# A change to a kernel

A Trainium2 kernel in Tile for eight cores. Each change is traced through the code before it is run; then its result is given, and at the end why.

## The inputs

From the reference program:

~~~python
D_MODEL = 1024
BATCH = 1
SEQ = 512
DEPTH = 2
N_EVEN = (DEPTH + 1) // 2
N_ODD = DEPTH // 2
D_A = D_MODEL // 2
D_B = D_MODEL // 2
CONV_A = 31
CONV_B = 3
D_IN_EVEN = 2 * D_A + 3 * D_B
D_RNN = D_MODEL
RNN_BLOCK = 256
RNN_HEADS = D_RNN // RNN_BLOCK
CONV_C = 4
LRU_C = 8.0
N_EXPERTS = 16
N_EXPERT_GROUPS = 4
EXPERTS_PER_GROUP = N_EXPERTS // N_EXPERT_GROUPS
TOP_K = 2
D_EXPERT = D_MODEL
MOE_BLOCK = 128
LN_EPS = 1e-5
ALPHA = (2.0 * DEPTH) ** 0.25
BETA = (8.0 * DEPTH) ** -0.25
kernel_name = "hybrid_conformer_shortconv_rglru_grouped_moe_deepnorm"
_drawn_inputs = setup_float32
def setup_float32(seed: int = 0) -> dict:
    key = jax.random.key(0)
    ks = jax.random.split(key, 26)
    nrm = lambda k, shape, s: jax.random.normal(k, shape, jnp.float32) * s
    a0 = jax.random.uniform(ks[19], (N_ODD, D_RNN), jnp.float32, 0.9, 0.999)
    s0 = a0 ** (1.0 / LRU_C)
    lam = jnp.log(s0) - jnp.log1p(-s0)
    return {
        "x": nrm(ks[0], (BATCH, SEQ, D_MODEL), 1.0),
        "ln1_g": 1.0 + nrm(ks[1], (DEPTH, D_MODEL), 0.02),
        "ln1_b": nrm(ks[2], (DEPTH, D_MODEL), 0.02),
        "ln2_g": 1.0 + nrm(ks[3], (DEPTH, D_MODEL), 0.02),
        "ln2_b": nrm(ks[4], (DEPTH, D_MODEL), 0.02),
        "even_w_in": nrm(ks[5], (N_EVEN, D_MODEL, D_IN_EVEN), D_MODEL ** -0.5),
        "even_a_dw": nrm(ks[6], (N_EVEN, CONV_A, D_A), CONV_A ** -0.5),
        "even_a_dw_b": nrm(ks[7], (N_EVEN, D_A), 0.02),
        "even_a_ln_g": 1.0 + nrm(ks[8], (N_EVEN, D_A), 0.02),
        "even_a_ln_b": nrm(ks[9], (N_EVEN, D_A), 0.02),
        "even_b_dw": nrm(ks[10], (N_EVEN, CONV_B, D_B), CONV_B ** -0.5),
        "even_w_out": nrm(ks[11], (N_EVEN, D_A + D_B, D_MODEL), BETA * (D_A + D_B) ** -0.5),
        "odd_w_in": nrm(ks[12], (N_ODD, D_MODEL, 2 * D_RNN), D_MODEL ** -0.5),
        "odd_c_dw": nrm(ks[13], (N_ODD, CONV_C, D_RNN), CONV_C ** -0.5),
        "odd_c_dw_b": nrm(ks[14], (N_ODD, D_RNN), 0.02),
        "odd_w_gate_a": nrm(ks[15], (N_ODD, RNN_HEADS, RNN_BLOCK, RNN_BLOCK), RNN_BLOCK ** -0.5),
        "odd_b_gate_a": nrm(ks[16], (N_ODD, RNN_HEADS, RNN_BLOCK), 0.02),
        "odd_w_gate_x": nrm(ks[17], (N_ODD, RNN_HEADS, RNN_BLOCK, RNN_BLOCK), RNN_BLOCK ** -0.5),
        "odd_b_gate_x": nrm(ks[18], (N_ODD, RNN_HEADS, RNN_BLOCK), 0.02),
        "odd_lam": lam,
        "odd_w_out": nrm(ks[20], (N_ODD, D_RNN, D_MODEL), BETA * D_RNN ** -0.5),
        "w_router": nrm(ks[21], (D_MODEL, N_EXPERTS), D_MODEL ** -0.5),
        "b_router": nrm(ks[22], (N_EXPERTS,), 0.01),
        "moe_w1": nrm(ks[23], (DEPTH, N_EXPERTS, D_MODEL, D_EXPERT), D_MODEL ** -0.5),
        "moe_w3": nrm(ks[24], (DEPTH, N_EXPERTS, D_MODEL, D_EXPERT), D_MODEL ** -0.5),
        "moe_w2": nrm(ks[25], (DEPTH, N_EXPERTS, D_EXPERT, D_MODEL), BETA * D_EXPERT ** -0.5),
    }
def setup_float32(seed=0):
    import zlib
    import numpy as np
    out = dict(_drawn_inputs(seed))
    spreads = {}
    factors = {'even_a_ln_g': 3.03, 'even_a_ln_b': 4.335, 'odd_b_gate_a': 32.962, 'odd_b_gate_x': 8.0}
    for name, (base, spread) in spreads.items():
        noise = np.random.default_rng([zlib.crc32(name.encode()), seed]).standard_normal(out[name].shape)
        drawn = base * np.exp(spread * noise) if base else spread * noise
        out[name] = __import__('jax').numpy.asarray(drawn.astype(out[name].dtype))
    for name, factor in factors.items():
        out[name] = (out[name] * factor).astype(out[name].dtype)
    return out
def setup_inputs():
    return {k: jnp.asarray(v).astype(jnp.bfloat16) for k, v in setup_float32(0).items()}
~~~

## The kernel

This version passes the check below.

~~~python
import numpy as np
import ml_dtypes
import concourse.bass as bass
from concourse import mybir
BF = mybir.dt.bfloat16
F32 = mybir.dt.float32
AF = mybir.ActivationFunctionType
ALU = mybir.AluOpType
AX = mybir.AxisListType
GROUP = [list(range(8))]
ALPHA = float((2.0 * 2) ** 0.25)
EPS = 1e-5
P = 128
CAP = 128
IN_W = 289
W0 = 67
OWN = 64
def input_shard_spec():
    c = ("core_a", "core_b", "hbm")
    g = ("core_a", "core_b")
    return {
        "even_a_dw": (None, None, g),
        "even_a_dw_b": (None, g),
        "even_b_dw": (None, None, g),
        "moe_w1": (None, c, None, None),
        "moe_w3": (None, c, None, None),
        "moe_w2": (None, c, None, None),
    }
def _tables():
    eye = np.eye(P, dtype=np.float32)
    tri = (np.arange(P)[:, None] < np.arange(P)[None, :]).astype(np.float32)
    iota = np.broadcast_to(np.arange(P, dtype=np.float32)[None, :], (P, P))
    one = np.ones((P, P), np.float32)
    consts = np.concatenate([eye, 0.5 * eye, one, one / 1024.0, one / 512.0, tri, iota], axis=1)
    core = np.zeros((8, P, 16), np.float32)
    for c in range(8):
        core[c, :, 9] = c % 2
        if c > 0:
            core[c, :, c - 1] = 1.0
            core[c, :, 8] = 1.0
    bf = ml_dtypes.bfloat16
    block = np.zeros((24, 24, 64), np.float32)
    for r in range(24):
        block[r, r, :] = 1.0
    return consts.astype(bf), block.reshape(24, 1536).astype(bf), core.reshape(8 * P, 16)
def kernel(tc, ins, outs):
    from contextlib import ExitStack
    nc = tc.nc
    with ExitStack() as ctx:
        ctx.enter_context(tc.manual_schedule())
        _body(ctx, tc, nc, ins, outs[0])
def _body(ctx, tc, nc, ins, out):
    pool = ctx.enter_context(tc.sbuf_pool(name="one", bufs=1))
    wpool = ctx.enter_context(tc.sbuf_pool(name="w", bufs=11))
    fpool = ctx.enter_context(tc.sbuf_pool(name="f", bufs=12))
    bpool = ctx.enter_context(tc.sbuf_pool(name="b", bufs=7))
    spool = ctx.enter_context(tc.sbuf_pool(name="s", bufs=2))
    pspool = ctx.enter_context(tc.psum_pool(name="ps", bufs=4))
    fxpool = ctx.enter_context(tc.psum_pool(name="fx", bufs=1))
    fx = [fxpool.tile([P, 512], F32, name="fx%d" % i) for i in range(4)]
    for i in range(4):
        nc.vector.memset(fx[i][:], 0.0)
    def ps(shape=(P, 512), dt=F32):
        return pspool.tile(list(shape), dt, tag="ps", name="ps")
    def ft(shape=(P, 8, W0), dt=F32):
        return fpool.tile(list(shape), dt, tag="f", name="ft")
    def bt(shape=(P, 8, W0)):
        return bpool.tile(list(shape), BF, tag="b", name="bt")
    def small(shape, dt=F32, tag=None):
        return spool.tile(list(shape), dt, tag=tag or "s%d" % int(np.prod(shape[1:])), name="sm")
    def bc(ap, shape, axis=1):
        return ap.unsqueeze(axis).to_broadcast(list(shape))
    consts_np, block_np, core_np = _tables()
    consts_d = nc.inline_tensor(consts_np, name="consts_tab")
    block_d = nc.inline_tensor(block_np, name="block_tab")
    core_d = nc.inline_tensor(core_np, name="core_tab")
    x = ins["x"]
    xw_all = wpool.tile([P, 4, 1024], BF, tag="w", name="xw")
    xw, xw2 = xw_all[:, 0:3], xw_all[:, 3]
    winA = wpool.tile([P, 4, 8, P], BF, tag="w", name="winA")
    diagA = wpool.tile([P, 31, P], BF, tag="w", name="diagA")
    xT = wpool.tile([P, 8, IN_W], BF, tag="w", name="xT")
    winB = spool.tile([P, 8, P], BF, tag="mine", name="winB")
    coret = pool.tile([P, 16], F32, name="coret")
    consts = pool.tile([P, 7 * P], BF, name="consts")
    prm = pool.tile([P, P], BF, name="prm")
    adw = pool.tile([P, P], BF, name="adw")
    nc.sync.dma_start(out=adw[0:31, :], in_=ins["even_a_dw"][0])
    nc.scalar.dma_start(out=consts[:], in_=consts_d[:, :])
    ident, half, ones, ones1k, ones512, tri, iota = (consts[:, i * P:(i + 1) * P] for i in range(7))
    nc.sync.dma_start(out=adw[31:34, :], in_=ins["even_b_dw"][0])
    nc.sync.dma_start(out=adw[34:35, :], in_=ins["even_a_dw_b"][:, :])
    sp_pid = nc.sync.partition_id()
    sp_g, sp_h = sp_pid // 2, sp_pid % 2
    act_pid = nc.scalar.partition_id()
    dve_pid = nc.vector.partition_id()
    dve_h, own_h = dve_pid % 2, dve_pid // 4
    wo0 = [wpool.tile([P, 8, 512], BF, tag="w", name="wo0%d" % h) for h in range(2)]
    wo0_d = ins["even_w_out"][0].rearrange("(k p) n -> p k n", p=P)
    nc.sync.dma_start(out=wo0[0][:, 0:3], in_=wo0_d[:, 0:3, 0:512])
    nc.sync.dma_start(out=xw[:, 1, :], in_=x[0, bass.ds(sp_h * 256, P), :])
    nc.sync.dma_start(out=xw[:, 2, :], in_=x[0, bass.ds(sp_h * 256 + P, P), :])
    nc.sync.dma_start(out=xw[64:128, 0, :], in_=x[0, bass.ds(((sp_h + 1) % 2) * 256 + 192, 64), :])
    nc.scalar.dma_start(out=coret[:], in_=core_d[bass.ds(act_pid * P, P), :])
    win0 = ins["even_w_in"][0].rearrange("(k p) n -> p k n", p=P)
    wsec = {}
    for i, (nm, c0) in enumerate((("ag", 512), ("av", 0), ("bc", 1536), ("bx", 2048), ("bb", 1024))):
        wsec[nm] = winA[:, i] if i < 4 else winB[:]
        nc.sync.dma_start(out=wsec[nm], in_=win0[:, :, bass.ds(sp_g * P + c0, P)])
    nc.sync.dma_start(out=xw2[64:128, :], in_=x[0, bass.ds(sp_pid * 64, 64), :])
    nc.sync.dma_start(out=xw2[0:64, :], in_=x[0, bass.ds(((sp_pid + 7) % 8) * 64, 64), :])
    row = 0
    prow = {}
    for nm in ("even_a_ln_g", "even_a_ln_b", "ln1_g", "ln1_b", "ln2_g", "ln2_b", "odd_lam"):
        n = int(np.prod(ins[nm].shape)) // P
        prow[nm] = row
        nc.gpsimd.dma_start(out=prm[row:row + n, :], in_=ins[nm][:, :].rearrange("l (k p) -> (l k) p", p=P))
        row += n
    prow["odd_c_dw"] = row
    nc.gpsimd.dma_start(out=prm[row:row + 32, :], in_=ins["odd_c_dw"][0].rearrange("t (k p) -> (t k) p", p=P))
    row += 32
    wr = pool.tile([P, 8, 16], BF, name="wr")
    nc.gpsimd.dma_start(out=wr[:], in_=ins["w_router"][:, :].rearrange("(k p) n -> p k n", p=P))
    brow = pool.tile([P, 16], BF, name="brow")
    nc.vector.memset(brow[:], 0.0)
    nc.gpsimd.dma_start(out=brow[0:1, :], in_=ins["b_router"][:].rearrange("(o n) -> o n", o=1))
    bias8 = pool.tile([24, P], BF, name="bias8")
    nc.gpsimd.dma_start(out=bias8[0:8, :], in_=ins["odd_c_dw_b"][:, :].rearrange("o (k p) -> (o k) p", p=P))
    nc.gpsimd.dma_start(out=bias8[8:16, :], in_=ins["odd_b_gate_a"][0].rearrange("h (k p) -> (h k) p", p=P))
    nc.gpsimd.dma_start(out=bias8[16:24, :], in_=ins["odd_b_gate_x"][0].rearrange("h (k p) -> (h k) p", p=P))
    block = pool.tile([24, 1536], BF, name="block")
    nc.gpsimd.dma_start(out=block[:], in_=block_d[:, :])
    epst = pool.tile([P, 2], F32, name="epst")
    nc.vector.memset(epst[:, 0:1], EPS)
    nc.vector.memset(epst[:, 1:2], 1e-30)
    dmy = pool.tile([P, 2], F32, name="dmy")
    nc.vector.memset(dmy[:], 1.0)
    def table(fn):
        nc.scalar.activation(dmy[:, 0:1], dmy[:, 1:2], fn)
    def warm(n):
        for _ in range(n):
            nc.tensor.matmul(fx[3][:, 0:P], lhsT=ident, rhs=ident, start=True, stop=True)
    table(AF.Tanh)
    NSLOT = 11
    pending = []
    state = {"free": NSLOT, "tiles": {}}
    def plan(key, src, c0):
        pending.append((key, src, c0))
    def pump(n, gate=False):
        for _ in range(min(n, len(pending))):
            key, src, c0 = pending.pop(0)
            state["free"] -= 1
            assert state["free"] >= 0
            if src is None:
                t = wpool.tile([P, 16, 256], BF, tag="w", name="wg")
                for o in (0, 8):
                    if gate:
                        nc.gpsimd.memset(t[0:1, o, 0:1], 0.0)
                nc.sync.dma_start(out=t[:, 0:8, :], in_=ins["odd_w_gate_a"][0].rearrange("h (k p) j -> p (h k) j", p=P))
                nc.sync.dma_start(out=t[:, 8:16, :], in_=ins["odd_w_gate_x"][0].rearrange("h (k p) j -> p (h k) j", p=P))
            else:
                t = wpool.tile([P, 8, 512], BF, tag="w", name="wt")
                if gate:
                    nc.gpsimd.memset(t[0:1, 0, 0:1], 0.0)
                nc.sync.dma_start(out=t[:], in_=src.rearrange("(k p) n -> p k n", p=P)[:, :, c0:c0 + 512])
            state["tiles"][key] = t
    def wget(key):
        return state["tiles"][key]
    def wfree(n):
        state["free"] += n
    def plan_moe(l):
        for e in range(2):
            w1, w3, w2 = (ins[n][l, e] for n in ("moe_w1", "moe_w3", "moe_w2"))
            for h in range(2):
                plan((l, e, "w1", h), w1, h * 512)
                plan((l, e, "w3", h), w3, h * 512)
            for h in range(2):
                plan((l, e, "w2", h), w2, h * 512)
    state["free"] -= 6
    nc.sync.dma_start(out=wo0[0][:, 3:8], in_=wo0_d[:, 3:8, 0:512])
    nc.sync.dma_start(out=wo0[1][:], in_=wo0_d[:, :, 512:1024])
    for h in range(2):
        state["tiles"][("wo0", h)] = wo0[h]
    plan_moe(0)
    win1 = ins["odd_w_in"][0]
    for h in range(2):
        plan(("wx", h), win1, 1024 + h * 512)
    plan("wg", None, 0)
    for h in range(2):
        plan(("wy", h), win1, h * 512)
    for h in range(2):
        plan(("wo1", h), ins["odd_w_out"][0], h * 512)
    plan_moe(1)
    prmT = pool.tile([P, P], F32, name="prmT")
    adwT = pool.tile([P, 35], F32, name="adwT")
    pt = ps((P, 35))
    nc.tensor.matmul(pt[:], lhsT=adw[0:35, :], rhs=ident[0:35, 0:35], start=True, stop=True)
    nc.vector.tensor_copy(adwT[:], pt[:])
    diagB = pool.tile([P, 3, P], BF, name="diagB")
    for k in range(3):
        nc.vector.tensor_scalar(diagB[:, k, :], ident, scalar1=adwT[:, 31 + k:32 + k], scalar2=None, op0=ALU.mult)
    identm = pool.tile([P, P], BF, name="identm")
    for k in range(31):
        col = adwT[:, k:k + 1]
        if k % 3 == 2:
            nc.scalar.activation(diagA[:, k, :], half, AF.Copy, scale=col)
        else:
            nc.vector.tensor_scalar(diagA[:, k, :], half, scalar1=col, scalar2=None, op0=ALU.mult)
    nc.vector.tensor_scalar(identm[:], ident, scalar1=coret[:, 9:10], scalar2=None, op0=ALU.mult)
    def pcol(nm, i):
        return prmT[:, prow[nm] + i:prow[nm] + i + 1]
    def load_prmT():
        pt2 = ps((P, row))
        nc.tensor.matmul(pt2[:], lhsT=prm[0:row, :], rhs=ident[0:row, 0:row], start=True, stop=True)
        nc.vector.tensor_copy(prmT[:, 0:row], pt2[:])
    diagC = pool.tile([P, 32, P], BF, name="diagC")
    def build_diagC():
        for i in range(32):
            nc.gpsimd.tensor_scalar(diagC[:, i, :], ident, scalar1=pcol("odd_c_dw", i), scalar2=None, op0=ALU.mult)
    spl = pool.tile([P, 8], F32, name="spl")
    def softplus():
        lamc = prmT[:, prow["odd_lam"]:prow["odd_lam"] + 8]
        s0, s1 = small((P, 8), tag="sp0"), small((P, 8), tag="sp1")
        nc.vector.tensor_scalar(s0[:], lamc, scalar1=-1.0, scalar2=None, op0=ALU.mult)
        nc.vector.tensor_tensor(s1[:], s0[:], lamc, op=ALU.max)
        nc.vector.tensor_scalar(s0[:], s0[:], scalar1=0.0, scalar2=None, op0=ALU.max)
        nc.scalar.activation(s1[:], s1[:], AF.Exp, scale=-1.0)
        nc.scalar.activation(s1[:], s1[:], AF.Ln, bias=1.0)
        nc.vector.tensor_tensor(spl[:], s0[:], s1[:], op=ALU.add)
        nc.vector.tensor_scalar(spl[:], spl[:], scalar1=-4.0, scalar2=None, op0=ALU.mult)
    def stats_tail(pm, n):
        mean = small((P, n), tag="st0")
        nc.vector.tensor_copy(mean[:], pm[:, 0, :])
        msq = small((P, n), tag="st1")
        nc.vector.tensor_tensor(msq[:], mean[:], mean[:], op=ALU.mult)
        var = small((P, n), tag="st2")
        nc.vector.scalar_tensor_tensor(var[:], in0=pm[:, 1, :], scalar=EPS, in1=msq[:], op0=ALU.add, op1=ALU.subtract)
        rstd = small((P, n), tag="st4")
        nc.scalar.activation(rstd[:], var[:], AF.Abs_reciprocal_sqrt)
        return mean, rstd
    def normalize(z, y, pm, nk, n):
        mean, rstd = stats_tail(pm, n)
        nc.vector.tensor_tensor(z[:], y[:], bc(mean[:], (P, nk, n)), op=ALU.subtract)
        return rstd
    def layer_norm(xb, halves, off, n, poff, g, b, l, then, dt=F32, after=lambda h, o: None):
        y, ysq, ybf = ft((P, 8, n)), bt((P, 8, n)), bt((P, 8, n))
        pm = ps((P, 2, n))
        sls = [slice(h * 4, h * 4 + 4) for h in range(2)]
        warm(8)
        for h, sl in enumerate(sls):
            nc.vector.scalar_tensor_tensor(y[:, sl, :], in0=xb[:, sl, off:off + n], scalar=ALPHA,
                                           in1=halves[h][:, :, poff:poff + n], op0=ALU.mult, op1=ALU.add)
            nc.scalar.activation(ysq[:, sl, :], y[:, sl, :], AF.Square)
            nc.vector.tensor_copy(ybf[:, sl, :], y[:, sl, :])
        for r, src in enumerate((ybf, ysq)):
            for k in range(8):
                nc.tensor.matmul(pm[:, r, :], lhsT=ones1k, rhs=src[:, k, :], start=(k == 0), stop=(k == 7))
        warm(48)
        z, o = ft((P, 8, n)), ft((P, 8, n), dt)
        rstd = normalize(z, y, pm, 8, n)
        then()
        for h, sl in enumerate(sls):
            nc.vector.tensor_tensor(z[:, sl, :], z[:, sl, :], bc(rstd[:], (P, 4, n)), op=ALU.mult)
            for k in range(h * 4, h * 4 + 4):
                gg, bb = pcol(g, l * 8 + k), pcol(b, l * 8 + k)
                if k in (0, 1, 4):
                    nc.scalar.activation(o[:, k, :], z[:, k, :], AF.Identity, scale=gg, bias=bb)
                else:
                    nc.vector.tensor_scalar(o[:, k, :], z[:, k, :], scalar1=gg, scalar2=bb, op0=ALU.mult, op1=ALU.add)
            after(h, o)
        return o
    every = pool.tile([P, 4, 1024], BF, name="every")
    everyg = pool.tile([P, 4, 16], BF, name="everyg")
    AGPAT = "R (p a) f -> S (R p) a f"
    AGSZ = {"p": 16, "a": 4}
    wrf = pool.tile([P, 8, 16], F32, name="wrf")
    def to_tokens(src_bf, off):
        pt = ps((64, 1024), BF)
        for k in range(8):
            nc.tensor.transpose(pt[:, k * P:(k + 1) * P], src_bf[:, k, off:off + 64], ident)
        return pt
    def route_logits(xf, off):
        pl = ps((64, 16))
        for k in range(8):
            nc.tensor.matmul(pl[:], lhsT=xf[:, k, off:off + 64], rhs=wrf[:, k, :], start=(k == 0), stop=False)
        nc.tensor.matmul(pl[:], lhsT=ones[:, 0:64], rhs=brow[:], start=False, stop=True)
        return pl
    def route(pl):
        nmx = small((64, 1), tag="r1")
        nc.vector.tensor_reduce(nmx[:], pl[:], axis=AX.X, op=ALU.max, negate=True)
        e = small((64, 4, 4), tag="r16a")
        nc.scalar.activation(e[:].rearrange("p a b -> p (a b)"), pl[:], AF.Exp, bias=nmx[:])
        m1 = small((64, 4), tag="r4a")
        nc.vector.tensor_reduce(m1[:], e[:], axis=AX.X, op=ALU.max)
        eq = small((64, 4, 4), tag="r16b")
        m1b = bc(m1[:], (64, 4, 4), 2)
        nc.vector.tensor_tensor(eq[:], e[:], m1b, op=ALU.is_equal)
        e2 = small((64, 4, 4), tag="r16c")
        nc.vector.scalar_tensor_tensor(e2[:], in0=eq[:], scalar=-4.0, in1=e[:], op0=ALU.mult, op1=ALU.add)
        m2 = small((64, 4), tag="r4b")
        nc.vector.tensor_reduce(m2[:], e2[:], axis=AX.X, op=ALU.max)
        gs = small((64, 4), tag="r4c")
        nc.vector.tensor_tensor(gs[:], m1[:], m2[:], op=ALU.add)
        gm = small((64, 1), tag="r1b")
        nc.vector.tensor_reduce(gm[:], gs[:], axis=AX.X, op=ALU.max)
        rg = small((64, 1), tag="r1c")
        nc.vector.reciprocal(rg[:], gm[:])
        gsel = small((64, 4), tag="r4d")
        nc.vector.tensor_scalar(gsel[:], gs[:], scalar1=gm[:], scalar2=rg[:], op0=ALU.is_equal, op1=ALU.mult)
        ge = small((64, 4, 4), tag="r16d")
        nc.vector.tensor_tensor(ge[:], e[:], bc(m2[:], (64, 4, 4), 2), op=ALU.is_ge)
        nc.vector.tensor_tensor(ge[:], ge[:], e[:], op=ALU.mult)
        gmine = small((64, 16), BF, tag="gm")
        nc.vector.tensor_tensor(gmine[:].rearrange("p (a b) -> p a b", a=4), ge[:], bc(gsel[:], (64, 4, 4), 2), op=ALU.mult)
        return gmine
    def gather_tokens(xf, off, npump):
        pl = route_logits(xf, off)
        hi = bt((P, 8, 64))
        for h in range(2):
            nc.vector.tensor_copy(hi[:, h * 4:h * 4 + 4, :], xf[:, h * 4:h * 4 + 4, off:off + 64])
        pt = to_tokens(hi, 0)
        gmine = route(pl)
        warm(65)
        mine = small((64, 1024), BF, tag="mine")
        nc.scalar.copy(mine[:, 0:512], pt[:, 0:512])
        nc.scalar.copy(mine[:, 512:1024], pt[:, 512:1024])
        if off:
            softplus()
        table(AF.Silu)
        with tc.collective(replica_groups=GROUP, shared_outs=[every[:], everyg[:]], sems=2) as cc:
            s0, s1 = cc.sems
            i1 = cc.remote_dma_broadcast_einops(everyg[:], gmine[:], remote_sem=s1, repeat=AGPAT, sizes=AGSZ)
            i0 = cc.remote_dma_broadcast_einops(every[:], mine[:], remote_sem=s0, repeat=AGPAT, sizes=AGSZ)
            pump(npump, True)
            cc.wait_inc(s1, i1, acquire=[everyg[:]])
            cc.wait_inc(s0, i0, acquire=[every[:]])
    a2a_src = pool.tile([P, 2, 8, 4, W0], BF, name="a2a_src")
    a2a_dst = pool.tile([P, 2, 8, 4 * W0], BF, name="a2a_dst")
    nc.gpsimd.memset(a2a_src[:, :, 0], 0.0)
    def moe(l, npump):
        g2 = small((P, 4, 2), tag="g2")
        nc.vector.tensor_copy(g2[:], everyg[:, :, bass.ds(dve_pid * 2, 2)])
        m2 = small((P, 4, 2), BF, tag="m2")
        mf = small((P, 4, 2), tag="mf")
        nc.vector.tensor_scalar(mf[:], g2[:], scalar1=0.0, scalar2=None, op0=ALU.is_gt)
        nc.vector.tensor_copy(m2[:], mf[:])
        pp = ps((P, 4, 2))
        pn = ps((P, 2))
        for a in range(4):
            nc.tensor.matmul(pn[:], lhsT=ones, rhs=m2[:, a, :], start=(a == 0), stop=(a == 3))
        nc.tensor.matmul(pp[:], lhsT=tri, rhs=m2[:], start=True, stop=False)
        for s in (1, 2, 3):
            nc.tensor.matmul(pp[:, s:4, :], lhsT=ones, rhs=m2[:, 0:4 - s, :], start=False, stop=(s == 3))
        cnt = small((P, 2), mybir.dt.int32, tag="cnt")
        nc.vector.tensor_scalar(cnt[:], pn[:], scalar1=8.0, scalar2=float(CAP), op0=ALU.max, op1=ALU.min)
        pos = small((P, 4, 2), tag="pos")
        nc.vector.scalar_tensor_tensor(pos[:], in0=pp[:], scalar=1.0, in1=mf[:], op0=ALU.add, op1=ALU.mult)
        nc.vector.tensor_scalar(pos[:], pos[:], scalar1=-1.0, scalar2=None, op0=ALU.add)
        gbf = small((P, 4, 2), BF, tag="gbf")
        nc.vector.tensor_copy(gbf[:], g2[:])
        pms = []
        for e in range(2):
            pm = small((P, 4, CAP), BF, tag="pm")
            nc.vector.tensor_tensor(pm[:], bc(iota[:, 0:CAP], (P, 4, CAP)), bc(pos[:, :, e], (P, 4, CAP), 2), op=ALU.is_equal)
            pms.append(pm)
        xgs, pts, ys, gsls = [], [], [], []
        nreg = [nc.tensor.shape_register(e) for e in range(2)]
        for e in range(2):
            n_e = nc.tensor.value_load(cnt[0:1, e:e + 1], min_val=8, max_val=CAP)
            nc.tensor.move_shape([nreg[e]], [[(1, n_e)]])
            if e == 0:
                warm(10)
            pm = pms[e]
            xg = bt((P, 8, CAP))
            for h in range(2):
                pg = fx[2 * e + h][:].rearrange("p (k t) -> p k t", t=CAP)
                for k in range(4):
                    for a in range(4):
                        nc.tensor.matmul(pg[:, k, :].shape_from_register(nreg[e]), lhsT=every[:, a, (h * 4 + k) * P:(h * 4 + k + 1) * P],
                                         rhs=pm[:, a, :].shape_from_register(nreg[e]), start=(a == 0), stop=(a == 3))
                if h == 0:
                    nc.vector.tensor_copy(xg[:, 0:4, :], pg)
                else:
                    nc.scalar.copy(xg[:, 4:8, :], pg)
            xgs.append(xg)
        for e in range(2):
            pm = pms[e]
            ptp = ps((P, 4, P), BF)
            for a in range(4):
                nc.tensor.transpose(ptp[:, a, :], pm[:, a, :], ident)
            pt = small((P, P, 4), BF, tag="pt")
            nc.vector.tensor_copy(pt[:].rearrange("s q a -> s a q"), ptp[:])
            pts.append(pt)
            pgt = ps((P, 1))
            for a in range(4):
                nc.tensor.matmul(pgt[:], lhsT=pm[:, a, :], rhs=gbf[:, a, e:e + 1], start=(a == 0), stop=(a == 3))
            gsl = small((P, 1), tag="gsl")
            nc.vector.tensor_copy(gsl[:], pgt[:])
            gsls.append(gsl)
        for e in range(2):
            xg, gsl = xgs[e], gsls[e]
            hT = bt((P, 8, CAP))
            for h in range(2):
                p1, p3 = (fx[2 * h + i][:].rearrange("p (j t) -> p j t", t=CAP) for i in range(2))
                for pt_, wt in ((p1, wget((l, e, "w1", h))), (p3, wget((l, e, "w3", h)))):
                    for j in range(4):
                        for k in range(8):
                            nc.tensor.matmul(pt_[:, j, :].shape_from_register(nreg[e]), lhsT=wt[:, k, j * P:(j + 1) * P],
                                             rhs=xg[:, k, :].shape_from_register(nreg[e]),
                                             start=(k == 0), stop=(k == 7))
                wfree(2)
                pump(npump.get((e, h), 0))
                sl = ft((P, 4, CAP))
                nc.scalar.activation(sl[:], p1, AF.Silu)
                nc.vector.tensor_tensor(hT[:, h * 4:h * 4 + 4, :], sl[:], p3, op=ALU.mult)
            if e == 1:
                table(AF.Abs_reciprocal_sqrt)
            y = small((P, 1024), BF, tag="y")
            pys = [ps((P, 512)), ps((P, 512))]
            for kk in range(2):
                for h in range(2):
                    for k in range(kk * 4, kk * 4 + 4):
                        nc.tensor.matmul(pys[h][:], lhsT=hT[:, k, :], rhs=wget((l, e, "w2", h))[:, k, :], start=(k == 0), stop=(k == 7))
            wfree(2)
            nc.vector.tensor_scalar(y[:, 0:512], pys[0][:], scalar1=gsl[:], scalar2=None, op0=ALU.mult)
            nc.scalar.activation(y[:, 512:1024], pys[1][:], AF.Copy, scale=gsl[:])
            ys.append(y)
        pcs = {}
        def combine(k, e):
            if e == 0:
                pcs[k] = fx[k] if k < 4 else ps((P, 512))
            nc.tensor.matmul(pcs[k][:], lhsT=ys[e][:, k * P:(k + 1) * P], rhs=pts[e][:].rearrange("s q a -> s (q a)"),
                             start=(e == 0), stop=(e == 1))
        for k in range(4):
            combine(k, 0)
        for h in range(2):
            for k in range(h * 4, h * 4 + 4):
                if h:
                    combine(k, 0)
                combine(k, 1)
                pv = pcs[k][:].rearrange("p (s t) -> p s t", t=64)
                if k % 2 == 0:
                    nc.vector.tensor_copy(a2a_src[:, h, :, k - h * 4, 3:W0], pv)
                else:
                    nc.scalar.copy(a2a_src[:, h, :, k - h * 4, 3:W0], pv)
            if l == 0:
                nc.vector.tensor_copy(a2a_src[:, h, 1:8, :, 0:3], a2a_src[:, h, 0:7, :, 64:67])
        with tc.collective(replica_groups=GROUP, shared_outs=[a2a_dst[:]], sems=2) as cc:
            incs = [cc.remote_dma_broadcast_einops(a2a_dst[:, h], a2a_src[:, h].rearrange("p s k t -> p s (k t)"),
                                                   remote_sem=cc.sems[h], rearrange="R p S f -> S p R f") for h in range(2)]
            pump(npump.get("sum", 0), True)
            for h in range(2):
                cc.wait_inc(cc.sems[h], incs[h], acquire=[a2a_dst[:, h]])
        warm(48)
        halves = []
        for h in range(2):
            pr = ps((P, 4, W0))
            for r in range(8):
                nc.tensor.matmul(pr[:], lhsT=ident, rhs=a2a_dst[:, h, r, :].rearrange("p (k t) -> p k t", t=W0),
                                 start=(r == 0), stop=(r == 7))
            halves.append(pr)
        return halves
    warm(30)
    for k in range(8):
        px = ps((P, IN_W))
        for i, c0, n, rhs in ((1, 33, P, ident), (2, 33 + P, P, ident), (0, 0, 33, identm[:, 95:128])):
            nc.tensor.matmul(px[:, c0:c0 + n], lhsT=xw[64 * (i == 0):P, i, k * P:(k + 1) * P], rhs=rhs[64 * (i == 0):P, :], start=True, stop=True)
        if k % 2 == 0:
            nc.vector.tensor_copy(xT[:, k, :], px[:])
        else:
            nc.scalar.copy(xT[:, k, :], px[:])
    def section(nm):
        pu = ps((P, IN_W))
        for k in range(8):
            nc.tensor.matmul(pu[:], lhsT=wsec[nm][:, k, :], rhs=xT[:, k, :], start=(k == 0), stop=(k == 7))
        return pu
    def windows(ap2d, off):
        v = ap2d[:, off:off + W0]
        return bass.AP(v.tensor, v.offset, [list(v.ap[0]), [64, 4], [1, W0]])
    m_src = [pool.tile([P, 8, W0], BF, name="m_src%d" % i) for i in range(2)]
    m_dst = [pool.tile([P, 8, W0], BF, name="m_dst%d" % i) for i in range(2)]
    for i in range(2):
        nc.gpsimd.memset(m_src[i][:], 0.0)
    mine_ = bass.ds(dve_h * 4, 4)
    pag = section("ag")
    tg = ft((P, IN_W))
    nc.scalar.activation(tg[:], pag[:], AF.Tanh, scale=0.5)
    table(AF.Abs_reciprocal_sqrt)
    pav = section("av")
    a2 = pool.tile([P, IN_W], BF, name="a2")
    nc.vector.scalar_tensor_tensor(a2[:], in0=tg[:], scalar=1.0, in1=pav[:], op0=ALU.add, op1=ALU.mult)
    pbc = section("bc")
    bcs = ft((P, IN_W))
    nc.scalar.copy(bcs[:], pbc[:])
    load_prmT()
    nc.vector.tensor_copy(wrf[:], wr[:])
    pa = ps((P, 4, W0))
    for k in range(31):
        nc.tensor.matmul(pa[:], lhsT=diagA[:, k, :], rhs=windows(a2, k), start=(k == 0), stop=(k == 30))
    nc.vector.tensor_scalar(m_src[0][:, mine_, :], pa[:], scalar1=adwT[:, 34:35], scalar2=None, op0=ALU.add)
    pbx = section("bx")
    bp = pool.tile([P, IN_W], BF, name="bp")
    nc.vector.tensor_tensor(bp[:], bcs[:], pbx[:], op=ALU.mult)
    pbb = section("bb")
    bbs = ft((P, IN_W))
    nc.scalar.copy(bbs[:], pbb[:])
    pcb = ps((P, 4, W0))
    for k in range(3):
        nc.tensor.matmul(pcb[:], lhsT=diagB[:, k, :], rhs=windows(bp, 28 + k), start=(k == 0), stop=(k == 2))
    def received(i):
        return m_dst[i][:].rearrange("p (g h) t -> p h g t", h=2)[:, bass.ds(own_h, 1)].rearrange("p o g t -> p (o g) t")
    araw = bt((P, 4, W0))
    wfree(4)
    with tc.collective(replica_groups=GROUP, shared_outs=[m[:] for m in m_dst], sems=2) as cc:
        for i in range(2):
            if i == 1:
                nc.vector.tensor_copy(araw[:], received(0))
                nc.vector.tensor_tensor(m_src[1][:, mine_, :], pcb[:], windows(bbs, 30), op=ALU.mult)
            inc = cc.remote_dma_broadcast_einops(m_dst[i][:], m_src[i][:], remote_sem=cc.sems[i], rearrange="R p S f -> S p R f")
            pump((1, 5)[i], True)
            cc.wait_inc(cc.sems[i], inc, acquire=[m_dst[i][:]])
    build_diagC()
    cat = pool.tile([P, 8, W0], BF, name="cat")
    asq = bt((P, 4, W0))
    nc.scalar.activation(asq[:], araw[:], AF.Square)
    warm(20)
    pm = ps((P, 2, W0))
    for r, src in enumerate((araw, asq)):
        for k in range(4):
            nc.tensor.matmul(pm[:, r, :], lhsT=ones512, rhs=src[:, k, :], start=(k == 0), stop=(k == 3))
    xo = pool.tile([P, 8, W0], BF, name="xo")
    pxo = [ps((P, 4, W0)) for _ in range(2)]
    for kk in range(8):
        nc.tensor.matmul(pxo[kk // 4][:, kk % 4, :], lhsT=xw2[:, kk * P:(kk + 1) * P], rhs=ident[:, 61:128], start=True, stop=True)
    za = ft((P, 4, W0))
    rstd = normalize(za, araw, pm, 4, W0)
    table(AF.Silu)
    nc.vector.tensor_tensor(za[:], za[:], bc(rstd[:], (P, 4, W0)), op=ALU.mult)
    for j in range(4):
        nc.scalar.activation(cat[:, j, :], za[:, j, :], AF.Silu, scale=pcol("even_a_ln_g", j), bias=pcol("even_a_ln_b", j))
    table(AF.Abs_reciprocal_sqrt)
    for h in range(2):
        nc.scalar.copy(xo[:, h * 4:h * 4 + 4, :], pxo[h][:])
    nc.vector.tensor_copy(cat[:, 4:8, :], received(1))
    halves = [ps((P, 4, W0)), ps((P, 4, W0))]
    for i, k in enumerate((4, 5, 6, 7, 0, 1, 2, 3)):
        for jj in range(8):
            h, j = jj // 4, jj % 4
            nc.tensor.matmul(halves[h][:, j, :], lhsT=wget(("wo0", h))[:, k, j * P:(j + 1) * P], rhs=cat[:, k, :],
                             start=(i == 0 and j == 0), stop=(i == 7 and j == 3), skip_group_check=True)
        if i == 3:
            warm(20)
    wfree(2)
    x1 = layer_norm(xo, halves, 0, W0, 0, "ln1_g", "ln1_b", 0, lambda: table(AF.Exp))
    gather_tokens(x1, 3, 5)
    halves = moe(0, {(0, 0): 2, (0, 1): 1, "sum": 8})
    x2 = layer_norm(x1, halves, 0, W0, 0, "ln2_g", "ln2_b", 0, lambda: table(AF.Tanh))
    x2b = bt((P, 8, W0))
    for h in range(2):
        sl = slice(h * 4, h * 4 + 4)
        nc.vector.tensor_copy(x2b[:, sl, 3:W0], x2[:, sl, 3:W0])
        nc.vector.tensor_scalar(x2b[:, sl, 0:3], x2[:, sl, 0:3], scalar1=coret[:, 8:9], scalar2=None, op0=ALU.mult)
    HS = (P, 4, OWN)
    xr, xcb = bt((P, 8, W0)), bt((P, 8, OWN))
    xcf, la, av, th, ix, bv, hl, ac, gl, y2 = (ft((P, 8, OWN)) for _ in range(10))
    a0 = pool.tile([P, 8, OWN], F32, name="a0")
    nc.gpsimd.memset(a0[:], 0.0)
    py = fx[0][:].rearrange("p (k t) -> p k t", t=OWN)
    cmine = pool.tile([P, 16], F32, name="cmine")
    fl = "p k t -> p (k t)"
    def project(h):
        pu = ps((P, 4, W0))
        for j in range(4):
            for k in range(8):
                nc.tensor.matmul(pu[:, j, :], lhsT=wget(("wx", h))[:, k, j * P:(j + 1) * P], rhs=x2b[:, k, :], start=(k == 0), stop=(k == 7))
        wfree(1)
        nc.scalar.copy(xr[:, h * 4:h * 4 + 4, :], pu[:])
    def bias(pt, t, h):
        nc.tensor.matmul(pt[:].rearrange("p j t -> p (j t)"), lhsT=bias8[:], rhs=block[:, t * 512 + h * 256:t * 512 + h * 256 + 256],
                         start=True, stop=False, skip_group_check=True)
    def conv(h):
        sl = slice(h * 4, h * 4 + 4)
        pc = ps(HS)
        bias(pc, 0, h)
        for j in range(4):
            jj = h * 4 + j
            for k in range(4):
                nc.tensor.matmul(pc[:, j, :], lhsT=diagC[:, k * 8 + jj, :], rhs=xr[:, jj, k:k + OWN], start=False, stop=(j == 3 and k == 3),
                                 skip_group_check=True)
        nc.vector.tensor_copy(xcb[:, sl, :], pc[:])
        nc.scalar.copy(xcf[:, sl, :], pc[:])
    def gates(h):
        out_ = []
        for gi in range(2):
            pg = ps(HS)
            bias(pg, gi + 1, h)
            for hd in range(2):
                for jt in range(2):
                    j = hd * 2 + jt
                    for kt in range(2):
                        c = h * 4 + hd * 2 + kt
                        nc.tensor.matmul(pg[:, j, :], lhsT=wget("wg")[:, gi * 8 + c, jt * P:(jt + 1) * P], rhs=xcb[:, c, :],
                                         start=False, stop=(j == 3 and kt == 1), skip_group_check=True)
            out_.append(pg)
        return out_
    def branch_y(h):
        for j in range(4):
            for k in range(8):
                nc.tensor.matmul(py[:, h * 4 + j, :], lhsT=wget(("wy", h))[:, k, j * P:(j + 1) * P], rhs=x2b[:, k, 3:W0], start=(k == 0), stop=(k == 7))
        wfree(1)
    project(0)
    project(1)
    for h in range(2):
        conv(h)
    pgs = [gates(h) for h in range(2)]
    wfree(1)
    branch_y(0)
    branch_y(1)
    S = [slice(0, 4), slice(4, 8)]
    for h, sl in enumerate(S):
        nc.scalar.activation(th[:, sl, :], pgs[h][0][:], AF.Tanh, scale=0.5)
        nc.scalar.activation(ix[:, sl, :], pgs[h][1][:], AF.Tanh, scale=0.5)
        nc.vector.scalar_tensor_tensor(la[:, sl, :], in0=th[:, sl, :], scalar=1.0, in1=bc(spl[:, sl], HS, 2), op0=ALU.add, op1=ALU.mult)
        nc.vector.scalar_tensor_tensor(ix[:, sl, :], in0=ix[:, sl, :], scalar=1.0, in1=xcf[:, sl, :], op0=ALU.add, op1=ALU.mult)
    for h, sl in enumerate(S):
        nc.scalar.activation(th[:, sl, :], la[:, sl, :], AF.Tanh, scale=-0.5)
        nc.scalar.activation(av[:, sl, :], la[:, sl, :], AF.Exp)
    table(AF.Sqrt)
    for h, sl in enumerate(S):
        nc.scalar.activation(th[:, sl, :], th[:, sl, :], AF.Sqrt, scale=0.25, bias=epst[:, 1:2])
        nc.vector.scalar_tensor_tensor(ix[:, sl, :], in0=av[:, sl, :], scalar=1.0, in1=ix[:, sl, :], op0=ALU.add, op1=ALU.mult)
        nc.vector.tensor_copy(a0[:, sl, 0:1], av[:, sl, 0:1])
        nc.vector.memset(av[:, sl, 0:1], 0.0)
        nc.vector.tensor_tensor_scan(ac[:, sl, :].rearrange(fl), av[:, sl, :].rearrange(fl), a0[:, sl, :].rearrange(fl), initial=0.0,
                                     op0=ALU.mult, op1=ALU.add)
        nc.vector.tensor_copy(cmine[:, h * 4:h * 4 + 4], ac[:, sl, OWN - 1])
    nc.scalar.activation(y2[:], py, AF.Square)
    table(AF.Tanh)
    for h, sl in enumerate(S):
        nc.vector.tensor_tensor(bv[:, sl, :], ix[:, sl, :], th[:, sl, :], op=ALU.mult)
        nc.vector.tensor_tensor_scan(hl[:, sl, :].rearrange(fl), av[:, sl, :].rearrange(fl), bv[:, sl, :].rearrange(fl), initial=0.0,
                                     op0=ALU.mult, op1=ALU.add)
        nc.vector.tensor_copy(cmine[:, 8 + h * 4:12 + h * 4], hl[:, sl, OWN - 1])
    nc.vector.tensor_scalar(y2[:], y2[:], scalar1=0.044715, scalar2=1.0, op0=ALU.mult, op1=ALU.add)
    nc.vector.tensor_tensor(y2[:], y2[:], py, op=ALU.mult)
    nc.scalar.activation(y2[:], y2[:], AF.Tanh, scale=0.7978845608028654)
    table(AF.Abs_reciprocal_sqrt)
    call = pool.tile([P, 8, 16], F32, name="call")
    with tc.collective(replica_groups=GROUP, shared_outs=[call[:]], sems=1) as cc:
        (s0_,) = cc.sems
        i0 = cc.remote_dma_broadcast_einops(call[:], cmine[:], remote_sem=s0_, repeat="R p f -> S p R f")
        pump(4, True)
        cc.wait_inc(s0_, i0, acquire=[call[:]])
    nc.vector.scalar_tensor_tensor(gl[:], in0=y2[:], scalar=1.0, in1=py, op0=ALU.add, op1=ALU.mult)
    nc.vector.scalar_tensor_tensor(hl[:], in0=gl[:], scalar=0.5, in1=hl[:], op0=ALU.mult, op1=ALU.mult)
    nc.vector.scalar_tensor_tensor(ac[:], in0=gl[:], scalar=0.5, in1=ac[:], op0=ALU.mult, op1=ALU.mult)
    ca, ch = small((P, 8, 8), tag="ca"), small((P, 8, 8), tag="ch")
    nc.vector.tensor_copy(ca[:].rearrange("p k r -> p r k"), call[:, :, 0:8])
    nc.vector.memset(ca[:, :, 0:1], 0.0)
    nc.vector.tensor_copy(ch[:].rearrange("p k r -> p r k"), call[:, :, 8:16])
    cs = small((P, 8, 8), tag="cs")
    nc.vector.tensor_tensor_scan(cs[:].rearrange(fl), ca[:].rearrange(fl), ch[:].rearrange(fl), initial=0.0, op0=ALU.mult, op1=ALU.add)
    nc.vector.tensor_tensor(cs[:], cs[:], bc(coret[:, 0:8], (P, 8, 8)), op=ALU.mult)
    hin = small((P, 8), tag="hin")
    nc.vector.tensor_reduce(hin[:], cs[:], axis=AX.X, op=ALU.add)
    ob = bt((P, 8, OWN))
    for k in range(8):
        nc.vector.scalar_tensor_tensor(ob[:, k, :], in0=ac[:, k, :], scalar=hin[:, k:k + 1], in1=hl[:, k, :], op0=ALU.mult, op1=ALU.add)
    warm(190)
    halves = [ps((P, 4, OWN)), ps((P, 4, OWN))]
    for k in range(8):
        for jj in range(8):
            h, j = jj // 4, jj % 4
            nc.tensor.matmul(halves[h][:, j, :], lhsT=wget(("wo1", h))[:, k, j * P:(j + 1) * P], rhs=ob[:, k, :],
                             start=(k == 0 and j == 0), stop=(k == 7 and j == 3), skip_group_check=True)
    wfree(2)
    x3 = layer_norm(x2, halves, 3, OWN, 0, "ln1_g", "ln1_b", 1, lambda: table(AF.Exp))
    gather_tokens(x3, 0, 3)
    halves = moe(1, {(0, 0): 2})
    mine = small((64, 1024), BF, tag="mine")
    def out_half(h, o):
        pt = ps((64, 512), BF)
        for k in range(4):
            nc.tensor.transpose(pt[:, k * P:(k + 1) * P], o[:, h * 4 + k, :], ident)
        nc.scalar.copy(mine[:, h * 512:h * 512 + 512], pt[:])
    layer_norm(x3, halves, 0, OWN, 3, "ln2_g", "ln2_b", 1, lambda: None, BF, out_half)
    fin = pool.tile([P, 2, 4, 512], BF, name="fin")
    with tc.collective(replica_groups=GROUP, shared_outs=[fin[:]], sems=2) as cc:
        incs = [cc.remote_dma_broadcast_einops(fin[:, h], mine[:, h * 512:(h + 1) * 512], remote_sem=cc.sems[h], repeat=AGPAT, sizes=AGSZ)
                for h in range(2)]
        for h in range(2):
            cc.wait_inc(cc.sems[h], incs[h], acquire=[fin[:, h]])
    for h, eng in enumerate((nc.sync, nc.scalar)):
        eng.dma_start(out=out[0].rearrange("(q a) f -> q a f", a=4)[:, :, h * 512:(h + 1) * 512], in_=fin[:, h])
~~~

## The check

Each version is built for the chip and then run in the instruction-level simulator with its race detector on. The run must end, and the outputs must be finite and agree with the reference within bounds. A version can fail by a data race, a semaphore race, a deadlock, NaN or inf, wrong values, a read of memory that it has not written, or a refusal by the build. The simulator fills memory that was never written with NaN and refuses most reads of bytes that still belong to an earlier tile. Tile gives a tile its slot at its first write; tiles of one tag take their slots in the order in which the code first writes them, while other ready work may be reordered; a deadlock over slots is found when the kernel is built.

## Change 1, to the kernel above

~~~diff
--- before.py
+++ after.py
@@ -337,6 +337,54 @@
     a2a_src = pool.tile([P, 2, 8, 4, W0], BF, name="a2a_src")
     a2a_dst = pool.tile([P, 2, 8, 4 * W0], BF, name="a2a_dst")
     nc.gpsimd.memset(a2a_src[:, :, 0], 0.0)
+    def more_slots(l, e, c, pos, gbf):
+        w1, w3, w2 = (ins[n][l, e].rearrange("(k p) n -> p k n", p=P) for n in ("moe_w1", "moe_w3", "moe_w2"))
+        def wtile(src, j):
+            t = ft((P, 8, P), BF)
+            nc.sync.dma_start(out=t[:], in_=src[:, :, j * P:(j + 1) * P])
+            return t
+        pc_ = small((P, 4), tag="mpos")
+        nc.vector.tensor_scalar(pc_[:], pos[:, :, e], scalar1=-float(CAP * c), scalar2=None, op0=ALU.add)
+        pm = small((P, 4, CAP), BF, tag="pm")
+        nc.vector.tensor_tensor(pm[:], bc(iota[:, 0:CAP], (P, 4, CAP)), bc(pc_[:], (P, 4, CAP), 2), op=ALU.is_equal)
+        xg, hT = bt((P, 8, CAP)), bt((P, 8, CAP))
+        for h in range(2):
+            pg = ps((P, 4, CAP))
+            for k in range(4):
+                for a in range(4):
+                    nc.tensor.matmul(pg[:, k, :], lhsT=every[:, a, (h * 4 + k) * P:(h * 4 + k + 1) * P], rhs=pm[:, a, :],
+                                     start=(a == 0), stop=(a == 3))
+            nc.vector.tensor_copy(xg[:, h * 4:h * 4 + 4, :], pg[:])
+        ptp = ps((P, 4, P), BF)
+        for a in range(4):
+            nc.tensor.transpose(ptp[:, a, :], pm[:, a, :], ident)
+        pt = small((P, P, 4), BF, tag="mpt")
+        nc.vector.tensor_copy(pt[:].rearrange("s q a -> s a q"), ptp[:])
+        pgt = ps((P, 1))
+        for a in range(4):
+            nc.tensor.matmul(pgt[:], lhsT=pm[:, a, :], rhs=gbf[:, a, e:e + 1], start=(a == 0), stop=(a == 3))
+        gsl = small((P, 1), tag="mgsl")
+        nc.vector.tensor_copy(gsl[:], pgt[:])
+        for j in range(8):
+            pf = ps((P, 2, CAP))
+            for i, src in enumerate((w1, w3)):
+                wt = wtile(src, j)
+                for k in range(8):
+                    nc.tensor.matmul(pf[:, i, :], lhsT=wt[:, k, :], rhs=xg[:, k, :], start=(k == 0), stop=(k == 7))
+            sl = small((P, CAP), tag="msl")
+            nc.scalar.activation(sl[:], pf[:, 0, :], AF.Silu)
+            nc.vector.tensor_tensor(hT[:, j, :], sl[:], pf[:, 1, :], op=ALU.mult)
+        for j in range(8):
+            wt = wtile(w2, j)
+            py_ = ps((P, P))
+            for k in range(8):
+                nc.tensor.matmul(py_[:], lhsT=hT[:, k, :], rhs=wt[:, k, :], start=(k == 0), stop=(k == 7))
+            y = small((P, P), BF, tag="my")
+            nc.vector.tensor_scalar(y[:], py_[:], scalar1=gsl[:], scalar2=None, op0=ALU.mult)
+            pc = ps((P, 512))
+            nc.tensor.matmul(pc[:], lhsT=y[:], rhs=pt[:].rearrange("s q a -> s (q a)"), start=True, stop=True)
+            dst = a2a_src[:, j // 4, :, j % 4, 3:W0]
+            nc.vector.tensor_tensor(dst, dst, pc[:].rearrange("p (s t) -> p s t", t=64), op=ALU.add)
     def moe(l, npump):
         g2 = small((P, 4, 2), tag="g2")
         nc.vector.tensor_copy(g2[:], everyg[:, :, bass.ds(dve_pid * 2, 2)])
@@ -353,6 +401,8 @@
             nc.tensor.matmul(pp[:, s:4, :], lhsT=ones, rhs=m2[:, 0:4 - s, :], start=False, stop=(s == 3))
         cnt = small((P, 2), mybir.dt.int32, tag="cnt")
         nc.vector.tensor_scalar(cnt[:], pn[:], scalar1=8.0, scalar2=float(CAP), op0=ALU.max, op1=ALU.min)
+        over = small((P, 1), mybir.dt.int32, tag="over")
+        nc.vector.tensor_reduce(over[:], pn[:], axis=AX.X, op=ALU.max)
         pos = small((P, 4, 2), tag="pos")
         nc.vector.scalar_tensor_tensor(pos[:], in0=pp[:], scalar=1.0, in1=mf[:], op0=ALU.add, op1=ALU.mult)
         nc.vector.tensor_scalar(pos[:], pos[:], scalar1=-1.0, scalar2=None, op0=ALU.add)
@@ -363,6 +413,7 @@
             pm = small((P, 4, CAP), BF, tag="pm")
             nc.vector.tensor_tensor(pm[:], bc(iota[:, 0:CAP], (P, 4, CAP)), bc(pos[:, :, e], (P, 4, CAP), 2), op=ALU.is_equal)
             pms.append(pm)
+        n_max = nc.values_load(over[0:1, 0:1], min_val=0, max_val=512)
         xgs, pts, ys, gsls = [], [], [], []
         nreg = [nc.tensor.shape_register(e) for e in range(2)]
         for e in range(2):
@@ -445,6 +496,13 @@
                     nc.scalar.copy(a2a_src[:, h, :, k - h * 4, 3:W0], pv)
             if l == 0:
                 nc.vector.tensor_copy(a2a_src[:, h, 1:8, :, 0:3], a2a_src[:, h, 0:7, :, 64:67])
+        with tc.If(n_max > CAP):
+            for e in range(2):
+                for c in range(1, 4):
+                    more_slots(l, e, c, pos, gbf)
+            if l == 0:
+                for h in range(2):
+                    nc.vector.tensor_copy(a2a_src[:, h, 1:8, :, 0:3], a2a_src[:, h, 0:7, :, 64:67])
         with tc.collective(replica_groups=GROUP, shared_outs=[a2a_dst[:]], sems=2) as cc:
             incs = [cc.remote_dma_broadcast_einops(a2a_dst[:, h], a2a_src[:, h].rearrange("p s k t -> p s (k t)"),
                                                    remote_sem=cc.sems[h], rearrange="R p S f -> S p R f") for h in range(2)]
~~~

### Trace

1. The diff, hunk by hunk.
 - `more_slots` is new. It reads `every`, `pos`, `gbf` and expert weights, and uses tags `f`, `b`, `ps`, `pm` plus new tags `mpos`, `mpt`, `mgsl`, `msl`, `my`. It adds into `a2a_src`.
 - `over`, int32 `[P,1]`, is a DVE max over `pn`.
 - `n_max` loads `over[0:1,0:1]` into registers.
 - `tc.If(n_max > CAP)` runs six `more_slots` calls and, for `l == 0`, repeats the halo copy. It stands before the `a2a` collective.

2. Does SBUF still hold everything? Bytes per partition, each tile rounded to 32:
 - `w`: 11 × 8192 = 90112. `f`: 12 × 2144 = 25728; the new bf16 `[8,128]` tile is 2048 and does not raise it. `b`: 7 × 2048 = 14336.
 - `s` before the change: `mine` 2048, `sp*` 64, `st*` 4 × 288 = 1152, routing tags 512, six small `moe` tags 192, `pm` 1024, `pt` 1024, `gsl` 32, `y` 2048, `ca`/`ch`/`cs` 768, `hin` 32. That is 8896, and 17792 at two buffers.
 - `one`: the large entries are `diagC`, `every` and `fin` at 8192 each, the two `a2a` tiles at 8576 each, `block` 3072, `m_src`/`m_dst` 4 × 1088, `a0` 2048, `consts` 1792. The rest (parameters, `wr`, `brow`, `bias8`, `prmT`, `adwT`, `diagB`, `identm`, `wrf`, `a2`, `bp`, `cat`, `xo`, `call` and the like) bring it to 60512.
 - The old total is 208480. New in `s`: 32 + 32 + 1024 + 32 + 512 + 256 = 1888, doubled 3776. The new total is 212256.
 The Trainium skill's SBUF page gives 224 KiB less 16 KiB of descriptor scratch, so about 212,800 usable. It fits with about 550 bytes to spare, which is narrow but positive.

3. PSUM: `bufs=4` for `ps` and four `fx` banks make all eight. Nothing is added to either pool. `pf` is 2 × 128 × 4 = 1024 bytes, `pg` and `pc` 2048, `ptp` bf16 1024, `py_` 512: each within a bank.

4. Can the conditional body find its slots? At the `If`, the four `pcs` tiles for k = 4..7 have had their last readers in `copy(a2a_src[...], pv)`. Inside, `pg`, `pg`, `ptp`, `pgt` are each evacuated by DVE before a fifth `ps` write needs a slot. In the first j trip `pf` takes a freed slot; in the `w2` loop `py_` and `pc` alternate, each read by one DVE op. In `f`, only the residual (`x1` or `x3`) stays live while `wt` tiles rotate through the others. In `b`, both `xgs` and both `hT` are finished, and two new ones are taken per call out of seven. In `s`, tag `pm` is taken a third time after both `pms` were consumed by the `transpose` and `pgt` matmuls. No slot is waited for that only code after the `If` frees.

5. Are `pos` and `gbf` still held? Each is one tile per layer under a tag with two buffers. Layer 0 calls read the first tile, layer 1 the second, and no further write of those tags occurs between. Both survive until the block.

6. Legality of `over`. `pn` is a PSUM f32 `[P,2]`, the only tensor input, and the output is 4 bytes wide in SBUF. The op is a max, not an accumulation, so no sum is rounded. The counts are integers up to 512, exact in fp32. Since `lhsT=ones`, all rows hold the same count, and row 0 is enough. `pn` was written by four matmuls with `start=(a == 0)` and `stop=(a == 3)`. All bytes of `over[0:1,0:1]` are written before the load, and 0..512 covers any count of 512 tokens.

7. Could the load on every engine make a cycle? It waits on DVE's `over`, which waits only on PE's `pn`. On SP and Pool it stands behind the five gated tiles of `gather_tokens`. Slot arithmetic: 11 − 6 = 5, `wfree(4)` gives 9, pumps of 1 and 5 leave 3, `wfree(2)` 5, pump 5 leaves 0. Those slots come free from conv and `wo0` work, all earlier than `moe`. The later `pump` at (0,0) waits on w1/w3 matmuls, which PE reaches without anything SP does after them. No engine waits on a later point of another.

8. Does the body compute the right thing if taken? For c = 1, `scalar1=-128`: position 130 becomes 2, position 5 becomes −123, an unselected token −1 becomes −129, so only slots 128..255 match `iota`. c = 3 reaches 511, the last possible position. `pg` groups over k run one after another in a bank, each closed before the next `start`, so clearing bits does not touch data of a finished group. The same holds for `pf` at i = 0 then i = 1. `wtile` loads columns j·128..j·128+127 as `[p,k,n]`: for w1 as `lhsT` this yields hidden block j, for w2 as `rhs` it yields output block j. `y` is `[slot, 128]`, and `pc` is `[d, 512 tokens]` through `pt`, which is built with the same `"s q a -> s a q"` view as in the main path.

9. `dst` is `[P,8,64]` SBUF bf16, the same view the main path writes. The add has `in0` SBUF and `in1` PSUM, so at most one PSUM tensor, as the PSUM page of the Trainium skill requires. Input and output are the same elements in the same order. Is the halo stale after the add? The repeated `tensor_copy(a2a_src[:, h, 1:8, :, 0:3], ...)` in the `If` rebuilds it; columns 64:67 are read and 0:3 written, which do not overlap.

10. Cores may branch differently. The collective lies outside the `If`, so every core sends and waits the same counts; a branching core only sends later. The sends read `a2a_src` as a tracked tile after the block. Silu inside leaves another activation table loaded; the later reciprocal square root gets its own.

11. If no expert exceeds 128 tokens (16 experts, 1024 picks, mean 64), the body is skipped and the values are the old ones. Inside, all tiles are written whole before being read: `xg` by two halves, `hT` by eight j.

12. How `tc.If` and `values_load` behave under `manual_schedule` is not in the printed lines and is not guessed at.

13. Weighing: no data or semaphore fault follows from the lines, slots are always available, and the arithmetic agrees. The closest point is SBUF space, closed at 212256 of about 212,800. The riskiest new access is the conditional add into `a2a_src`, closed by the halo copy and by the collective that follows the block. The forecast is a pass, with a build refusal as the main alternative.

Verdict before the run: it passes the check (chance of passing: 72 in 100).

### Result

The version deadlocked.

~~~text
concourse.bass_interp.DeadlockException: Deadlock detected!
Tile ft_1449 (needed by I-1391, BassTileConditionalBlock from kernel.py::499) is waiting for a slot of tag 'f' of pool 'f' (bufs=12); only 1 of that tag's slots is held (by ft_700), but this control-flow block can't start until as many are free as its body uses.
If the tiles on a line above must be live at the same time, raise bufs= for their tag or give some of them another tag.
Core 0, ins I-3650, InstRemoteDMABroadcastHostgenTriggerAnt from kernel.py::506 deadlocked waiting for instruction I-1391, BassTileConditionalBlock from kernel.py::499 to start in instruction I-3650
Core 0, ins I-3651, InstRegisterAlu from kernel.py::506 deadlocked waiting for instruction I-3650, InstRemoteDMABroadcastHostgenTriggerAnt from kernel.py::506 to start in instruction I-3651
Core 0, ins I-3652, InstRemoteDMABroadcastHostgenTriggerAnt from kernel.py::507 deadlocked waiting for instruction I-3650, InstRemoteDMABroadcastHostgenTriggerAnt from kernel.py::506 to complete in instruction I-3652
Core 0, ins I-3652, InstRemoteDMABroadcastHostgenTriggerAnt from kernel.py::507 deadlocked waiting for instruction I-3551, InstTensorTensor from kernel.py::387 to complete in instruction I-3652
Core 0, ins I-3652, InstRemoteDMABroadcastHostgenTriggerAnt from kernel.py::507 deadlocked waiting for instruction I-3567, InstTensorTensor from kernel.py::387 to complete in instruction I-3652
Core 0, ins I-3652, InstRemoteDMABroadcastHostgenTriggerAnt from kernel.py::507 deadlocked waiting for instruction I-3648, InstTensorCopy from kernel.py::505 to complete in instruction I-3652
Core 0, ins I-3652, InstRemoteDMABroadcastHostgenTriggerAnt from kernel.py::
~~~

## Trying a fix

The message names `I-1391`, the `tc.If` block, whose tile `ft_1449` wants a slot of tag `f`: `bufs=12`, one held, by `ft_700`. The block starts only when as many slots are free as its body uses. `wtile` takes 16 tiles for w1/w3 and 8 for w2 per call, 144 over six calls, so the body evidently uses all 12. One holder is enough to stop it: likely `x1`, which `layer_norm` reads after `moe(0, ...)`, behind the block. The sends at lines 506 and 507 only follow; the last line is cut. The setting line is `t = ft((P, 8, P), BF)`. `x3` repeats the fault in layer 1. A repair needs a tag that nothing holds across the block. Tag `b` is one: its tiles are finished there, its slots already measure 2048 bytes, and no space is added.

~~~diff
--- before.py
+++ after.py
@@ -341,5 +341,5 @@
         w1, w3, w2 = (ins[n][l, e].rearrange("(k p) n -> p k n", p=P) for n in ("moe_w1", "moe_w3", "moe_w2"))
         def wtile(src, j):
-            t = ft((P, 8, P), BF)
+            t = bt((P, 8, P))
             nc.sync.dma_start(out=t[:], in_=src[:, :, j * P:(j + 1) * P])
             return t
~~~

With no `f` tile in the body, `x1` and `x3` may stay live. Tag `b` has seven slots, all free once the last `hT` is read; inside a call `xg` and `hT` hold two and the weights rotate over five. SBUF stays at the traced total. The remaining risk is a second fault behind this one: another tag the block needs whole, such as `ps` or `pm`, or the conditional's behaviour on eight cores when it runs. Chance of passing: 76 in 100.

The patched version passed the check.

The pass confirms that moving the weight tiles off tag `f` ends the wait, in both layers; the slot count of the body comes from the message instead: with one of 12 slots held, 11 were free and the block still could not start, so its body uses all 12. That `ft_700` is `x1` is read from the code, since the message gives only the tile's name. The pass does not show that any core took the branch: if no expert exceeds 128 tokens, the body is built but never run. The patched version was not run on a chip. The patch cures the fault for the check and keeps the whole change. The weights rotate over five slots while `xg` and `hT` are both live, and over six in the `w2` loop, where `xg` is no longer read. The try's sentence that a repair needs a tag that nothing holds across the block is too strict: it is enough that the free slots cover what the body uses. One more slot of tag `f` would take 2144 bytes, more than is spare, and a body of 144 such tiles would use that slot too. A tag of their own would need 2048 bytes per slot, with about 550 spare by the trace.

## Why change 1 failed

By the message's rule, a control-flow block "can't start until as many are free as its body uses", so here a tile that the body does not use and that is still read behind the block takes a slot from it for good. `x1` is such a tile: `gather_tokens` reads it in front of the block, and the `layer_norm` after `moe` reads it again behind. That left 11 slots for a body that uses 12. Before the change no conditional block stood here: tiles of tag `f` were taken one at a time, and each needed only one free slot. On tag `b` every holder has its last reader in front of the block, so the wait can end.

On a chip. The build stops while the instructions are being ordered, so no program exists and nothing reaches a chip.

The trace in hindsight. Step 4 went wrong. It saw the decisive fact, "only the residual (`x1` or `x3`) stays live while `wt` tiles rotate through the others", and treated the conditional body like straight code. That rotation inside the body suffices was assumed without checking.

Its closing claim, that no slot is waited for that only code after the `If` frees, is therefore false. So is the end of step 7, which looked for a cycle among engines and the tag `w` but not at the block as a whole. Step 13's "slots are always available" repeats the error.

Step 4 also noted that in `b` both `xgs` and both `hT` are finished. That observation holds, and the patched version rests on it. Step 12 set aside the behaviour of `tc.If`, the very place of the fault.

To carry over. When a `tc.If` body takes tiles from a tag shared with outer code, compare the slots its body uses with `bufs` minus the tiles of that tag that were written before the block, are not used in it and are still used after it. A body that rotates through every slot cannot start while one such tile, which the body itself does not use, is live.
